# A change to a kernel

A Trainium2 kernel in raw Bass. Each change is traced through the code before it is run; then its result is given, and at the end why.

## The inputs

From the reference program:

~~~python
D_MODEL = 1024
BATCH = 1
SEQ = 256
DEPTH = 2
HEAD_DIM = 64
DIL_PAIRS = ((128, 1), (512, 4), (2048, 16))
N_DIL_GROUPS = len(DIL_PAIRS)
DIL_HEADS_PER_GROUP = 4
DIL_HEADS = N_DIL_GROUPS * DIL_HEADS_PER_GROUP
SB_HEADS = 4
DIL_WIDTH = DIL_HEADS * HEAD_DIM
SB_WIDTH = SB_HEADS * HEAD_DIM
DIL_OUT_WIDTH = DIL_HEADS_PER_GROUP * HEAD_DIM
N_BRANCHES = 2
IN_COLS = 3 * DIL_WIDTH + 3 * SB_WIDTH + N_BRANCHES * D_MODEL
D_FF = 2816
CONV_WIDTH = 3
ROPE_THETA = 500000.0
ROPE_DIM = HEAD_DIM // 4
Q_BLOCK = 128
NORM_EPS = 1e-5
MAX_POS_OFFSET = 4096
MASK_VALUE = -1e30
CHUNK = 64
N_MEM = 256
EPS = 1e-6
NEG_INF = -1e30
H_A = 8
DH_A = 64
D_LAT = 128
H_IDX = 8
DH_IDX = 64
TOPK_MAX = 256
H_B = 4
DH_B = 64
H_C = 16
H_C_KV = 2
G_C = H_C // H_C_KV
DH_C = 64
WINDOW = 128
WIN_CHUNKS = WINDOW // CHUNK
BAND = (WIN_CHUNKS + 1) * CHUNK
H_X = 4
DH_X = 64
D_FF_2 = 4 * D_MODEL
N_BUCKETS = 32
MAX_DIST = 1024
H_BIAS = H_A + H_B + H_C
N_EVEN = (DEPTH + 1) // 2
N_ODD = DEPTH // 2
def setup_inputs(seed=0):
    out = dict(first_inputs(seed))
    for name, value in second_inputs(seed + 1).items():
        if name != "x":
            out[name + "_2"] = value
    return out
def setup_inputs(seed=0):
    import zlib
    import numpy as np
    out = dict(_drawn_inputs(seed))
    spreads = {}
    factors = {'od_sinks_2': 8.0}
    for name, (base, spread) in spreads.items():
        noise = np.random.default_rng([zlib.crc32(name.encode()), seed]).standard_normal(out[name].shape)
        drawn = base * np.exp(spread * noise) if base else spread * noise
        out[name] = __import__('jax').numpy.asarray(drawn.astype(out[name].dtype))
    for name, factor in factors.items():
        out[name] = (out[name] * factor).astype(out[name].dtype)
    return out
~~~

## The kernel

This version passes the check below. Parts that the changes do not touch are left out, as marked.

~~~python
from contextlib import ExitStack
import concourse.bass as bass
import numpy as np
from concourse import mybir
F32 = mybir.dt.float32
F32R = mybir.dt.float32r
BF16 = mybir.dt.bfloat16
I32 = mybir.dt.int32
ALU = mybir.AluOpType
ACT = mybir.ActivationFunctionType
AX = mybir.AxisListType
P = 128
TT = 2
SEQ = TT * P
# ... lines 15 to 17 left out
HD = 64
# ... lines 19 to 48 left out
SCALE = HD ** -0.5
# ... lines 50 to 59 left out
C_ID, C_SBM, C_ADM, C_HOT, C_INV, C_ONE, C_TRI = 0, 128, 512, 768, 1280, 1288, 1416
# ... lines 61 to 158 left out
def packed_weights(inputs):
    parts = []
    for _, pieces in weight_jobs():
# ... lines 162 to 165 left out
def build_network(nc, a, out):
    plan = Plan()
    at = 0
    for key, pieces in weight_jobs():
        loads = []
        for _, _, _, kc, _, n in pieces:
# ... lines 172 to 225 left out
    with ExitStack() as ctx:
# ... lines 227 to 242 left out
        work = sb("work", [P, 4608])
# ... lines 244 to 258 left out
        ps = ctx.enter_context(nc.psum_tensor("ps", [P, 8, 512], F32))
        band_dram = nc.dram_tensor("band", [NBIAS, BAND_SKEW * (PITCH + 1) + PITCH], F32, kind="Internal").ap()
        ident = cst[:, C_ID:C_ID + P]
# ... lines 262 to 269 left out
        cand = region[:, 7040:7296], work[:, 2560:2816]
        up_a, up_as, up_b = (work[:, 512 * i:512 * i + 512] for i in range(3))
        rstd_row = work[:, 1536:1536 + SEQ]
        low_part = work[:, 4096:4608]
        cv = work[:, 2048:2560]
        sl = work[:, 2560:3072]
        ut = work[:, 3072:3584]
        junk = work[:, 3072:4096]
        junk2 = qT[:, 0:8, :].rearrange("p b n -> p (b n)")
        junk_act = work[:, 0:2048].rearrange("p (i n) -> p i n", i=4)
        ystep = work[:, 2048:4096].rearrange("p (t n) -> p t n", t=TT)
        rt = work[:, 0:1536].rearrange("p (i t h d) -> p i t h d", i=4, t=TT, h=24)
        turned_in = o_nat[:].rearrange("p t (k n) -> p (t k) n", n=SEQ)
        sum_rows = work[:, 1024:1024 + 2 * P]
        band_rows = gain_b[0:NBIAS, 0:BAND_W]
        uk_nat = work[:, 0:512].rearrange("p (b n) -> p b n", b=4)
        ukT = work[:, 512:1024].rearrange("p (b n) -> p b n", b=4)
        uv = work[:, 1024:1536]
        kdup = work[:, 1536:2048]
# ... lines 289 to 355 left out
        at_x = sem("at_x")
        at_joint = sem("at_joint")
        at_ya = sem("at_ya")
        at_yd = sem("at_yd")
        at_o = sem("at_o")
# ... lines 361 to 438 left out
        def dilated_units():
            us = []
            for qt in range(TT):
                nk = P * (qt + 1)
                for h in range(HG):
                    parts, pv = [], []
                    for g in range(NG):
# ... lines 446 to 448 left out
                        pv += [proj[:, s, 1536 + i * HD:1536 + i * HD + HD] for s in range(qt + 1)]
# ... lines 450 to 474 left out
        def dsa_heads():
            hs = []
            for i in range(HA):
                b = half(i)
                hs.append((lambda qt, i=i, b=b: qT[b:b + 64, 8 + i // 2, qt * P:qt * P + P],
                           lambda nk, i=i, b=b: qT[b:b + 64, 12 + i // 2, 0:nk], causal, band_of(i),
                           lambda s, i=i: proj[:, s, HD * i:HD * i + HD], 2 * HB + i, out_beside(i), True))
            return hs
        def odd_heads():
            hs = []
            for i in range(HC):
                b, kv = half(i), i // 8
                hs.append((lambda qt, i=i, b=b: qT[b:b + 64, i // 2, qt * P:qt * P + P],
                           lambda nk, kv=kv, b=b: qT[b:b + 64, 8 + kv, 0:nk], causal, band_of(i),
                           lambda s, kv=kv: proj[:, s, 1152 + HD * kv:1152 + HD * kv + HD], i, out_columns(i), False))
            return hs
        def cross_heads():
            hs = []
            for i in range(HX):
                b = half(i)
                hs.append((lambda qt, i=i, b=b: qT[b:b + 64, i // 2, qt * P:qt * P + P],
                           lambda nk, i=i, b=b: qT[b:b + 64, 2 + i // 2, 0:nk], lambda qt: SEQ, lambda qt, nk: None,
                           lambda s, i=i: kvn[:, s, 256 + HD * i:256 + HD * i + HD], i, lambda qt, i=i: (6 + qt, P * (i // 2)), False))
            return hs
        stages = []
        for l in range(DEPTH):
            stages.append((("dil", l), dilated_units()))
        for l in range(DEPTH):
            if l % 2 == 0:
                heads = even_heads() + dsa_heads()
            else:
                heads = odd_heads()
            us = [head_unit(qt, *h) for j in range(0, len(heads), 2) for qt in range(TT) for h in heads[j:j + 2]]
            stages.append((("even" if l % 2 == 0 else "odd", l), us))
            stages.append((("cross", l), [head_unit(qt, *h) for qt in range(TT) for h in cross_heads()]))
        first_unit, n_units = {}, 0
        units_of = {}
        for k, us in stages:
            for d in us:
                d["wide"] = us[-1]["w"] > SEQ
                d["narrow"] = d["wide"] and d["w"] < 512
                d["deep"] = k[0] == "cross"
                d["joint"] = k[0] == "even" and d["slot"] < 2 * HB
                d["pair"], d["at"] = (us.index(d) // 4, (0, P, 2 * P, 4 * P)[us.index(d) % 4]) if k[0] == "even" else (None, None)
                d["columns"] = k[0] in ("odd", "cross")
                d["across"] = d["columns"] or k[0] == "even" and not d["joint"]
                d["bank"] = (0, 2, 6, 0)[us.index(d) // 2] + us.index(d) % 2 if d["deep"] else None
            first_unit[k], units_of[k] = n_units, us
            n_units += len(us)
        copied_by = []
        n_copies = {"dve": 0, "act": 0}
        for k, us in stages:
            for i, d in enumerate(us):
                if d["wide"]:
                    eng = ("dve", "act")[i % 2] if i < len(us) - 1 else "dve"
                elif k[0] == "even":
                    eng = "act" if d["joint"] or d["qt"] else "dve"
                else:
                    eng = (("dve", "dve", "dve", "act") if d["deep"] else ("act", "dve", "dve", "dve"))[i // 2 % 4]
                n_copies[eng] += d["wide"] or i % (4 if d["joint"] else 2) == 0
                copied_by.append((eng, n_copies[eng]))
        n_joint = 2 * HB * TT // 2
        low_by_pool = sorted([2 * plan.jobs["w1", l, 1][0] + h for l in range(DEPTH) for h in range(2)] +
                             [2 * plan.jobs["wo", l][0] + 1 for l in range(DEPTH)] + [2 * plan.jobs["w1", l, 0][0] for l in range(DEPTH)])
        def wait_lo(eng, m):
            if m in low_by_pool:
                eng.wait_ge(lo_pool, low_by_pool.index(m) + 1)
# ... lines 542 to 597 left out
        def sbk(h):
            return work[:, 3072 + 384 * h:3072 + 384 * (h + 1)]
        def sba(h):
            return work[:, 1536 + 384 * h:1536 + 384 * (h + 1)]
# ... lines 602 to 605 left out
        def sbz(h):
            return work[:, 384 * h:384 * (h + 1)]
        def kdup2(tt, kv):
            return kdup[:, (2 * tt + kv) * P:(2 * tt + kv + 1) * P]
        def step_of(first, u, d):
            if d["pair"] is not None:
                at = 768 * (d["pair"] % 4) + d["at"]
                return work[:, at:at + d["w"]]
            at = first + (384 * (u % 4) if d["narrow"] else 768 * (u % 2) if d["wide"] else SEQ * (u % 4))
            return work[:, at:at + d["w"]]
        def slot_free(i):
            return 0 if i < 4 else 2 if i == 4 else i - 1
        def scores_of(u, d):
            if d["narrow"]:
                return ps[:, u % 4, 0:d["w"]]
            if d["wide"]:
                return ps[:, 2 * (u % 2):2 * (u % 2) + 2, :].rearrange("p b n -> p (b n)")[:, 0:d["w"]]
            if d["deep"]:
                return ps[:, d["bank"], 0:d["w"]]
            if d["pair"] is not None:
                wide_banks = (6, 2) if d["pair"] < 5 else (7, 3) if d["pair"] < 7 else (3, 6)
                return ps[:, (wide_banks if d["qt"] else (0, 1))[u % 2], 0:d["w"]]
            if d["columns"]:
                return ps[:, ((0, 1), (7, 3))[u // 2 % 2][u % 2], 0:d["w"]]
            return ps[:, u % 2, 0:d["w"]]
        def scores_pair(d):
            return ps[:, d["bank"]:d["bank"] + 2, 0:SEQ]
        def turned(u, d):
            if d["narrow"]:
                return scores_of(u, d)
            if d["wide"]:
                return ps[:, 4:6, :].rearrange("p b n -> p (b n)")[:, 0:d["w"]]
            if d["joint"]:
                return ps[:, 4 + d["pair"] % 2, P * d["qt"]:P * d["qt"] + d["w"]]
            at = d["w"] * (u % 2)
            return ps[:, 4 + u // 2 % 2, at:at + d["w"]]
        def pair_width(d):
            return 3 * P if d["joint"] else 2 * d["w"]
        def turned_pair(u, d):
            if d["joint"]:
                return ps[:, 4 + d["pair"] % 2, 0:pair_width(d)]
            return ps[:, 4 + u // 2 % 2, 0:pair_width(d)]
        def values_of(u, d, pair=False):
            if d["wide"]:
                at = 3072 + (384 * (u % 4) if d["narrow"] else 768 * (u % 2))
                return work[:, at:at + d["w"]]
            at = 3072 + 512 * (u // 2 % 3)
            if d["joint"]:
                at = 3072 + 3 * P * d["pair"]
                return work[:, at:at + pair_width(d)] if pair else work[:, at + P * d["qt"]:at + P * d["qt"] + d["w"]]
            if d["pair"] is not None:
                at = 3072 + 768 * (d["pair"] % 2) + SEQ * d["qt"]
            if pair:
                return work[:, at:at + pair_width(d)]
            at += d["w"] * (u % 2)
            return work[:, at:at + d["w"]]
        def bank_of(key):
            if key[0] == "qk2" and key[2] in (2, 3):
                return 2
            if key[0] == "qkx" and key[2] == 2:
                return 5
            if key[0] == "ox":
                return 2 + key[2]
            if key[0] == "y1" and key[2] == "b":
                return 6
            if key[0] == "o2" and key[1] % 2 and key[2] < 2:
                return (2, 0)[key[2]]
            if key[0] == "o2" and key[1] % 2 == 0 and key[2] >= 2:
                return (6, 2)[key[2] - 2]
            if key[0] == "xm":
                return ((4, 5, 0, 1), (0, 1, 2, 3))[key[2]][key[3]]
            if key[0] == "xx":
                return (4, 5, 0, 1)[key[2]]
            return 4 + plan.groups[key] % 2
        def odd_heads_at(g):
            return o_nat[:, g // 2, 512 * (g % 2):512 * (g % 2) + 512]
        def odd_spread(g):
            at = (1024, 2560)[g % 2]
            return work[:, at:at + 512]
        def dsa_heads_at(g):
            return o_nat[:, g, 0:512]
        def dsa_spread_at(g):
            return work[:, 768 * g:768 * g + 512]
        def pair_free(s):
            return 0 if s < 4 else 8 if s == 4 else 4 * (s - 1)
        def dsa_slots(g):
            return slice(2 * HB + 4 * g, 2 * HB + 4 * g + 4)
        def index_banks(key):
            _, _, qt, g = key
# ... lines 695 to 709 left out
        def _(sp):
            x_src = a["x"][0].rearrange("(t p) d -> p t d", p=P)
            first, second = plan.chunks[0][2], plan.chunks[1][2]
            h = HALF
            sp.dma_start(raw[:, 0, 0:512], first[:, 0:512]).then_inc(first_block_in, 16)
            sp.dma_start(turned_in[:, 1:4, :], a["x_turned"][:, 1:4, :]).then_inc(x_mid_turned_in, 16)
            sp.dma_start(raw[:, 0, 512:h], first[:, 512:h]).then_inc(first_half_in, 16)
            sp.dma_start(raw[:, 0, h:CH], first[:, h:CH]).then_inc(landed[0], 16)
# ... lines 718 to 721 left out
            for n in range(2, NCH):
# ... lines 723 to 725 left out
                if n == RAW + 2:
# ... lines 727 to 729 left out
                    sp.dma_start(work[0:NBUCKET, 3840:3840 + NBIAS], a["rel_bias_table_2"]).then_inc(rows_in, 16)
                    sp.dma_start(ident, a["cst"][:, C_ID:C_ID + P]).then_inc(ident_in, 16)
# ... lines 732 to 748 left out
        def _(pool):
# ... lines 750 to 763 left out
            def split_low(m):
                n, h = divmod(m, 2)
                kc, cols, _ = plan.chunks[n]
# ... lines 767 to 780 left out
            def spread_shares(l):
                pool.wait_ge(share_ready, l + 1)
                nc.gpsimd.tensor_copy(spread.rearrange("p (t h d) -> p t h d", t=TT, h=HG), rden[:, :, 0:HG].unsqueeze(3).to_broadcast([P, TT, HG, HD])
# ... lines 784 to 832 left out
            for l in range(DEPTH):
# ... lines 834 to 837 left out
                if l % 2 == 0:
# ... lines 839 to 843 left out
                    def spread_shares(g):
                        pool.wait_ge(dsa_weights, 2 * (l // 2) + g + 1)
                        pool.wait_ge(at_x, first_unit["even", l] + 4 * (5 + g))
                        nc.gpsimd.tensor_copy(dsa_spread_at(g).rearrange("p (t h d) -> p t h d", t=TT, h=HG),
                                              rden[:, :, dsa_slots(g)].unsqueeze(3).to_broadcast([P, TT, HG, HD])).then_inc(dsa_spread, 1)
# ... lines 849 to 856 left out
                else:
                    n_odd = HG * (l // 2)
                    def spread_weights(g):
# ... lines 860 to 862 left out
                        nc.gpsimd.tensor_copy(odd_spread(g).rearrange("p (t h d) -> p t h d", t=TT, h=HG),
                                              rden[:, :, HG * g:HG * g + HG].unsqueeze(3).to_broadcast([P, TT, HG, HD])).then_inc(shares_spread, 1)
                    spread_weights(0)
                    spread_weights(1)
                    for g in range(2):
                        blk = slice(2 * g, 2 * g + 2)
# ... lines 869 to 872 left out
                for k, key in enumerate(("y2", "yx", "ym")):
# ... lines 874 to 878 left out
                    if key == "yx":
# ... lines 880 to 882 left out
                        for tt in range(TT):
                            pool.wait_ge(cross_weights, TT * l + tt + 1)
                            nc.gpsimd.tensor_copy(cross_spread_at(tt).rearrange("p (h d) -> p h d", h=HX),
                                                  rden[:, tt, 0:HX].unsqueeze(2).to_broadcast([P, HX, HD])).then_inc(cross_spread, 1)
# ... lines 887 to 904 left out
        def _(pe):
            def half_chunk(n, h, hi, lo, k0, outs, first, final, stream=None, at=(0, 0), middle=None):
                kc, cols, _ = plan.chunks[n]
# ... lines 908 to 914 left out
                if 0 < m < HL:
                    for tt in range(TT):
                        for k in range(kh):
                            kx, rows_ = k0 + h * kh + k, slice(tt * P, tt * P + P)
                            for c0, w, bank in outs[tt]:
                                for a_part in (hi, lo):
                                    nc.tensor.matmul(ps[:, bank, 0:w], a_part[:, kx, rows_], wh[:, k, c0:c0 + w],
                                                     start=first and h == 0 and k == 0 and a_part is hi, stop=False)
                    wait_lo(pe, m)
                    for tt in range(TT):
                        for k in range(kh):
                            kx, rows_ = k0 + h * kh + k, slice(tt * P, tt * P + P)
                            for c0, w, bank in outs[tt]:
                                mm = nc.tensor.matmul(ps[:, bank, 0:w], hi[:, kx, rows_], wl[:, k, c0:c0 + w], start=False,
                                                      stop=final and h == 1 and k == kh - 1)
                        mm.then_inc(pe_out, 1)
                    if stream:
                        stream["turn_to"](place + stream["ahead"])
                    return
                for tt in range(TT):
                    rows_ = slice(tt * P, tt * P + P)
                    for k in range(kh):
                        kx = k0 + h * kh + k
                        for c0, w, bank in outs[tt]:
                            o = ps[:, bank, at[tt]:at[tt] + w]
                            nc.tensor.matmul(o, hi[:, kx, rows_], wh[:, k, c0:c0 + w], start=first and h == 0 and k == 0 and (tt == 0 or at[1] == 0),
# ... lines 941 to 943 left out
                        for c0, w, bank in outs[tt]:
                            o = ps[:, bank, at[tt]:at[tt] + w]
                            nc.tensor.matmul(o, hi[:, kx, rows_], wl[:, k, c0:c0 + w], start=False, stop=False)
                        for c0, w, bank in outs[tt]:
                            o = ps[:, bank, at[tt]:at[tt] + w]
                            mm = nc.tensor.matmul(o, lo[:, kx, rows_], wh[:, k, c0:c0 + w], start=False,
# ... lines 950 to 953 left out
                if stream:
                    stream["turn_to"](place + stream["ahead"])
            def turned_half(n, h, bank0, stream=None):
# ... lines 957 to 965 left out
                for k0 in range(0, kh, step):
                    if stream and k0:
                        stream["need"](place(2 * h + 1))
                    for f in range(2):
                        both, top = ps[:, bank0 + f, :], ps[:, bank0 + f, 0:SEQ]
                        w = slice(f * P, f * P + P)
# ... lines 972 to 979 left out
                        if stream and k0 == f == h == 0:
                            stream["turn_to"](3)
# ... lines 982 to 1006 left out
            def spread_row(key, l):
                pe.wait_ge(rstd_ready, rs_count[key, l])
                for tt in range(TT):
                    i = NORM[key, l]
                    mm = nc.tensor.transpose(ps[:, 0, tt * P:tt * P + P], rstd[:, i, tt:tt + 1].to_broadcast([P, P]), ident)
# ... lines 1012 to 1022 left out
            def column_chunk(n, hi, lo, k0, bank, first, inside=None, last=None):
                for c in range(2):
                    for h in range(2):
# ... lines 1026 to 1029 left out
                        for tt in range(TT):
                            xh, xl = (t[:, k0 + h, tt * P:tt * P + P] for t in (hi, lo))
                            o = ps[:, bank(tt, c), :]
                            nc.tensor.matmul(o, xh, wh, start=first and h == 0, stop=False)
# ... lines 1034 to 1061 left out
            def tall_job(key, hi, lo, k0, bank, first, final, between=None, stream=None, inside=None, last=None):
                ids = plan.jobs[key]
                for j, i in enumerate(ids):
# ... lines 1065 to 1067 left out
                    if key in by_columns and i == ids[-1]:
                        column_chunk(i, hi, lo, k0 + 2 * j, bank, first and j == 0, inside, last)
                        continue
                    outs = [[(0, 512, bank(tt, 0)), (512, 512, bank(tt, 1))] for tt in range(TT)]
                    for h in range(2):
                        half_chunk(i, h, hi, lo, k0 + 2 * j, outs, first and j == 0, final and j == len(ids) - 1, stream)
# ... lines 1074 to 1085 left out
            def turn_blocks(key, srcs):
                bank = group_bank(key)
                for j, src in enumerate(srcs):
                    mm = nc.tensor.transpose(bank[:, j * P:j * P + P], src, ident)
                mm.then_inc(pe_grp, 1)
            def spare(n, bank):
                for _ in range(n):
                    nc.tensor.matmul(ps[:, bank, :], ident_b[:], ident_b[:].unsqueeze(1).to_broadcast([P, 4, P]), start=True, stop=True)
            def stream(tag, l, src, ready, gs=(0, 1, 2, 3), spares=(0, 0, 0), ahead=2, each=False, rest=False, shares=None):
                turned, waited = [0], [0]
                def turn_to(i):
# ... lines 1097 to 1112 left out
                def need(i):
                    while waited[0] <= i:
                        turn_to(3 if rest and waited[0] == 1 else waited[0] + ahead - 1)
# ... lines 1116 to 1122 left out
                return dict(turn_to=turn_to, need=need, place=gs.index, ahead=ahead)
# ... lines 1124 to 1127 left out
            def attention_steps(key):
                us, u0 = units_of[key], first_unit[key]
                wide_units = us[-1]["w"] > SEQ
                def scores(i):
                    pair = [(u0 + i + j, us[i + j]) for j in range(2)]
                    if pair[0][1]["deep"]:
                        if i == 6:
                            pe.wait_ge(at_e, u0 + 2)
                    elif pair[0][1]["columns"]:
                        pe.wait_ge(at_t, u0 + max(i - 2, 0))
                    elif pair[0][1]["narrow"]:
                        if u0:
                            pe.wait_ge(at_t, u0)
                    elif u0 + i:
                        pe.wait_ge(at_t, u0 + i)
                        if wide_units and i == 4:
                            wait_copied(pe, u0 + 2)
                            wait_copied(pe, u0 + 3)
                    for (c0, n, q, k), (c1, _, q1, k1) in zip(pair[0][1]["parts"], pair[1][1]["parts"]):
                        m0 = nc.tensor.matmul(scores_of(*pair[0])[:, c0:c0 + n], q, k, start=True, stop=pair[0][1]["sel"] is None)
                        m1 = nc.tensor.matmul(scores_of(*pair[1])[:, c1:c1 + n], q1, k1, start=True, stop=pair[1][1]["sel"] is None)
                    if pair[0][1]["sel"] is not None:
                        m0, m1 = [nc.tensor.matmul(scores_of(u, d), ident_b[:], d["sel"], start=False, stop=True) for u, d in pair]
                    m0.then_inc(at_s, 1)
                    m1.then_inc(at_s, 1)
                def turn(i):
                    u, d = u0 + i, us[i]
                    pe.wait_ge(at_e, u + 1)
                    back = 4
                    if wide_units:
                        if not d["narrow"]:
                            wait_copied(pe, u - 1)
                    elif u >= back:
                        wait_copied(pe, u - back)
                    for b in range(d["w"] // P):
                        at = b * P
                        mm = nc.tensor.transpose(turned(u, d)[:, at:at + P], step_of(1536, u, d)[:, at:at + P], ident)
                    mm.then_inc(at_x, 1)
                def turn_joint(i):
                    u, d = u0 + i, us[i]
                    pe.wait_ge(at_joint, n_joint * (key[1] // 2) + i // 2 + 1)
                    if i >= 8:
                        wait_copied(pe, u - 8)
                    for b in range(d["w"] // P):
                        at = b * P
                        mm = nc.tensor.transpose(turned(u, d)[:, at:at + P], step_of(1536, u, d)[:, at:at + P], ident)
                    mm.then_inc(at_x, 2)
                def values(i):
                    u, d = u0 + i, us[i]
                    wait_copied(pe, u)
                    vw = d["pv"][0].shape[-1]
                    o = ps[:, d["o_bank"], d["o_col"]:d["o_col"] + vw]
                    for b, v in enumerate(d["pv"]):
                        mm = nc.tensor.matmul(o, values_of(u, d)[:, b * P:b * P + P], v, start=b == 0, stop=b == len(d["pv"]) - 1)
                    mm.then_inc(at_o, 2 if d["joint"] else 1)
                def column_values(i):
                    pair = [(u0 + i + j, us[i + j]) for j in range(2)]
                    for u, _ in pair:
                        wait_copied(pe, u)
                    n = len(us[i]["pv"])
                    for b in range(n):
                        for u, d in pair:
                            row = half(d["slot"])
                            mm = nc.tensor.matmul(ps[row:row + HD, d["o_bank"], d["o_col"]:d["o_col"] + P], d["pv"][b],
# ... lines 1192 to 1237 left out
            def memory_stream(l):
                return dict(turn_to=lambda i: None, need=lambda g: pe.wait_ge(mem_lo, 4 * l + g + 1), place=(0, 1, 2, 3).index, ahead=0)
# ... lines 1240 to 1242 left out
            for _ in range(WARM):
                nc.tensor.matmul(ps[:, 0, :], sel[:, 0:P], sel[:, 0:P].unsqueeze(1).to_broadcast([P, 4, P]), start=True, stop=True)
            def turn_bias():
# ... lines 1246 to 1248 left out
                nc.tensor.matmul(bank[0:NBIAS, :], work[0:NBUCKET, 3840:3840 + NBIAS], cst[0:NBUCKET, C_HOT:C_HOT + BAND_W],
                                 start=True, stop=True).then_inc(pe_grp, 1)
            sx = dict(turn_to=lambda i: None, need=lambda g: pe.wait_ge(x_lo, g + 1), place=(0, 1, 2, 3).index, ahead=0)
# ... lines 1252 to 1269 left out
            for l in range(DEPTH):
# ... lines 1271 to 1341 left out
                for h in range(0, HG, 2):
                    pe.wait_ge(sb_att, HG * l + h + 2)
                    def head_out(i, q0, q1):
                        return bank[i * HD:(i + 1) * HD, SEQ * (h // 2) + q0:SEQ * (h // 2) + q1]
                    def value(i, s):
                        return proj[:, s, 2816 + (h + i) * HD:2816 + (h + i + 1) * HD]
# ... lines 1348 to 1352 left out
                def turn_shares():
# ... lines 1354 to 1356 left out
                    for b in range(2):
                        for qt in range(TT):
                            mm = nc.tensor.transpose(bank[:, SEQ * b + P * qt:SEQ * b + P * qt + P], spread[:, SEQ * qt + P * b:SEQ * qt + P * b + P], ident)
# ... lines 1360 to 1378 left out
                _, turn_head, _ = attention_steps(("dil", l))
# ... lines 1380 to 1383 left out
                tall_job(("pa", l), mhi, mlo, 4, lambda tt, c: 4 + 2 * c + tt, True, True, last=lambda: sm["turn_to"](0))
                sm["turn_to"](1)
                sf = stream("xf", l, x, x_half(x_count("mix", l)), rest=True)
                wide_job(("out1", l, 0), mhi, mlo, [yb(0, 0), yb(1, 0)], stream=sm,
                         middles={1: lambda: sm["turn_to"](3)})
                wide_job(("out1", l, 1), mhi, mlo, [yb(0, 1), yb(1, 1)], before={2: lambda: sf["turn_to"](1)})
# ... lines 1390 to 1397 left out
                def down(b):
                    pe.wait_ge(ulo, NFB * l + b + 1)
                    tall_job(("down", l, b), mhi, mlo, 2 * (b % 4), lambda tt, c: yb(tt, c), b == 0, b == NFB - 1,
                             inside=(lambda: sx["turn_to"](1)) if l + 1 < DEPTH else None)
# ... lines 1402 to 1413 left out
            for l in range(DEPTH):
# ... lines 1415 to 1420 left out
                sx["turn_to"](1)
# ... lines 1422 to 1493 left out
                if even:
# ... lines 1495 to 1498 left out
                    _, turn, values = attention_steps(("even", l))
                    def scores(s):
                        fours = [(u0 + 4 * s + j, us[4 * s + j]) for j in range(4)]
                        for qt in range(TT):
                            pair = fours[2 * qt:2 * qt + 2]
                            pe.wait_ge(at_t, u0 + 4 * s - (0 if qt or not s else 2))
                            mms = []
                            for u, d in pair:
                                (_, _, q, k), = d["parts"]
                                mms.append(nc.tensor.matmul(scores_of(u, d), q, k, start=True, stop=d["sel"] is None))
                            if pair[0][1]["joint"]:
# ... lines 1510 to 1517 left out
                    so = stream("o2", l, o_nat, lambda h: pe.wait_ge(dsa_spread, 2 * (l // 2) + 2) if h else pe.wait_ge(diff_ready, TT * (l // 2 + 1)),
                                O2_GROUPS[0], shares=dsa_spread_at)
                    pe.wait_ge(ev_act, evs_act2(l, "in2", order[-2]))
                    scores(0)
                    in2_half(last, 0)
                    groups_at(99)
                    scores(1)
                    in2_half(last, 1)
                    taken("qkb", 3)
                    scores(2)
                    both_of(turn, 0)
                    in2_half(last, 2)
                    scores(3)
                    both_of(turn, 1)
                    in2_half(last, 3)
                    pe.wait_ge(sel_ready, TT)
                    scores(4)
                    both_of(turn, 2)
                    pe.wait_ge(ev_act, evs_act2(l, "in2", order[-1]))
                    scores(5)
                    both_of(turn, 3)
                    for s in range(4):
                        both_of(values, s)
                    scores(6)
                    both_of(turn, 4)
                    pe.wait_ge(diff_taken, TT * (l // 2) + 1)
                    scores(7)
                    both_of(turn, 5)
                    both_of(values, 4)
                    both_of(turn, 6)
                    both_of(values, 5)
                    both_of(turn, 7)
                    so["turn_to"](0)
                    both_of(values, 6)
                    so["turn_to"](1)
                    both_of(values, 7)
                else:
                    n_odd = HG * (l // 2)
                    def turn_weights(g):
                        pe.wait_ge(shares_spread, n_odd + g + 1)
                        if g == 0:
                            pe.wait_ge(heads_out, n_odd + 2)
                        if g == 1:
                            pe.wait_ge(at_t, first_unit["odd", l] + len(units_of["odd", l]) - 2)
                        s = odd_spread(g)
                        turn_blocks(("o2", l, g), [s[:, SEQ * qt + P * b:SEQ * qt + P * b + P] for b in range(2) for qt in range(TT)])
                    def need_heads(g):
                        if g == 1:
                            turn_weights(2)
                            turn_weights(3)
                        pe.wait_ge(heads_lo, n_odd + g + 1)
                    so = dict(turn_to=lambda i: None, need=need_heads, place=O2_GROUPS[1].index, ahead=0)
                    pe.wait_ge(grp_dve, plan.by_number[plan.groups["qk2", l, 4]][2])
                    taken("qk2", 1)
                    scores, turn, values = attention_steps(("odd", l))
                    n = len(units_of["odd", l])
                    def both_of(step, i):
                        step(i)
                        step(i + 2)
                    both_of(scores, 0)
                    in2_half(last, 2)
                    both_of(scores, 4)
                    both_of(turn, 0)
# ... lines 1581 to 1601 left out
                    half_chunk(plan.jobs["out2", l, 0][0], 0, mhi, mlo, 0, [[(0, 512, y2b(tt, 0))] for tt in range(TT)], True, False, so)
                    both_of(values, n - 4)
                wide_job(("out2", l, 0), mhi, mlo, [y2b(0, 0), y2b(1, 0)], stream=so, ks=O2_CHUNKS[l % 2], skip=l % 2)
# ... lines 1605 to 1607 left out
                sxx["turn_to"](0)
                memory_half(l, "k", 1, 2, middle=lambda: sxx["turn_to"](3))
                def query(tt, gs):
                    n = plan.jobs["wq", l][0]
                    for g in gs:
# ... lines 1613 to 1619 left out
                        rows_ = slice(tt * P, tt * P + P)
                        for k in (2 * g, 2 * g + 1):
                            nc.tensor.matmul(o, mhi[:, k, rows_], wh[:, k % 4, :], start=k == 0, stop=False)
                            m0 = nc.tensor.matmul(o, mhi[:, k, rows_], wl[:, k % 4, :], start=False, stop=False)
                            m1 = nc.tensor.matmul(o, mlo[:, k, rows_], wh[:, k % 4, :], start=False, stop=k == KD - 1)
                        if tt == 0:
                            sxx["turn_to"](g + 2)
# ... lines 1627 to 1654 left out
                def first_up():
                    def turn_to(tt, g):
# ... lines 1657 to 1661 left out
                    def high(step, tt, g, fs=(0, 1)):
                        m, (wh, _) = weights(step, g)
# ... lines 1664 to 1667 left out
                        rows_ = slice(tt * P, tt * P + P)
                        for f in fs:
                            both = ps[:, step_bank(step) + f, :].rearrange("p (i n) -> p i n", i=2)[:, :, rows_]
                            for k in (2 * g, 2 * g + 1):
                                nc.tensor.matmul(both, wh[:, k % 4, f * P:f * P + P], act2[:, k, :, rows_], start=k == 0 and tt == 0, stop=False)
                    def low_weights(step, g):
                        m, (_, wl) = weights(step, g)
# ... lines 1675 to 1682 left out
                    for g in range(3):
                        turn_to(0, g)
# ... lines 1685 to 1687 left out
                    turn_to(0, 3)
# ... lines 1689 to 1692 left out
                    turn_to(1, 0)
                    high(1, 0, 2)
                    high(0, 0, 3)
                    turn_to(1, 1)
                    high(1, 0, 3)
                    for g in range(4):
                        high(0, 1, g)
                        if g < 2:
                            turn_to(1, g + 2)
# ... lines 1702 to 1750 left out
        def _(act):
# ... lines 1752 to 1757 left out
            def split_half(m_last):
                while n_split[0] <= min(m_last, 2 * NCH - 1):
                    m = n_split[0]
                    n, h = divmod(m, 2)
                    kc, cols, _ = plan.chunks[n]
# ... lines 1763 to 1798 left out
            def loaded_hi(g, row, signal, first=None):
                ins = nc.scalar.activation(ahi[:, 2 * g, :], turned_in[:, 2 * g, :], ACT.Copy, scale=gains[:, 2 * g, row:row + 1])
                if first:
                    ins.then_inc(first, 1)
# ... lines 1803 to 1811 left out
            def attention(key, each=None):
                us, u0 = units_of[key], first_unit[key]
                n, wide_units = len(us), us[-1]["wide"]
                def exponents(i):
                    u, d = u0 + i, us[i]
                    act.wait_ge(at_t, u + 1)
                    if wide_units:
                        if u0 + slot_free(i):
                            act.wait_ge(at_x, u0 + slot_free(i))
                    elif key[0] == "odd":
                        act.wait_ge(at_x, u - 3)
                    s = d["slot"]
                    nc.scalar.activation(step_of(1536, u, d), step_of(0, u, d), ACT.Exp, scale=-1.0,
                                         bias=low[:, d["qt"], s:s + 1], accum_out=den[:, d["qt"], s:s + 1]).then_inc(at_e, 1)
                if key[0] == "odd":
                    for i in range(0, n + 4, 4):
# ... lines 1828 to 1831 left out
                        if j >= 0 and copied_by[u0 + j][0] == "act":
                            act.wait_ge(at_x, u0 + j + 2)
# ... lines 1834 to 1841 left out
                if wide_units:
                    def copied(j):
                        act.wait_ge(at_x, u0 + j + 1)
# ... lines 1845 to 1854 left out
                def copied(s):
                    i = 4 * s if us[4 * s]["joint"] else 4 * s + 2
                    act.wait_ge(at_x, u0 + 4 * s + 4)
# ... lines 1858 to 1894 left out
            for l in range(DEPTH):
# ... lines 1896 to 1910 left out
                for j in range(QKV1 // 512):
                    split_half(2 * plan.jobs["in1", l, j][-1] + 4)
                    scaled(("in1", l, j), ("x1", l), lambda tt: proj[:, tt, 512 * j:512 * j + 512], 512, [yb(0, j), yb(1, j)])
                    if l == 0 and j == 1:
                        take_bias()
                        act.wait_ge(ident_in, 16)
                        nc.scalar.copy(ident_b[:], ident).then_inc(ident_b_ready, 1)
# ... lines 1918 to 2002 left out
            for l in range(DEPTH):
# ... lines 2004 to 2088 left out
                else:
                    n_odd = HG * (l // 2)
                    def sink_share(part):
                        heads = slice(8 * part, 8 * part + 8)
                        act.wait_ge(sink_arg, part + 1)
                        nc.scalar.activation(small[:, 12:14, heads], small[:, 14:16, heads], ACT.Exp).then_inc(sink_exp, 1)
                    def take_heads(g):
                        act.wait_ge(at_o, first_unit["odd", l] + 8 * (g + 1))
# ... lines 2097 to 2124 left out
                    attention(("odd", l), each=odd_between)
# ... lines 2126 to 2167 left out
                for i, d in enumerate(us):
                    u = u0 + i
                    act.wait_ge(at_t, u + 1)
                    act.wait_ge(at_x, u - 3)
                    s = d["slot"]
                    nc.scalar.activation(step_of(1536, u, d), scores_of(u, d), ACT.Exp, scale=-1.0,
                                         bias=low[:, d["qt"], s:s + 1], accum_out=den[:, d["qt"], s:s + 1]).then_inc(at_e, 1)
                def copied(p):
                    u, d = u0 + 2 * p, us[2 * p]
                    act.wait_ge(at_x, u + 2)
# ... lines 2178 to 2236 left out
        def _(dve):
# ... lines 2238 to 2248 left out
            def split_half(m_last):
                while n_split[0] <= min(m_last, 2 * NCH - 1):
# ... lines 2251 to 2255 left out
                    kc, cols, _ = plan.chunks[n]
# ... lines 2257 to 2273 left out
            def stream_lo(tag, l, hi, lo, row=None, gs=range(4), col=None):
                for g in gs:
# ... lines 2276 to 2278 left out
                    at = slice(2 * g, 2 * g + 2)
# ... lines 2280 to 2312 left out
            def attention(key, before=None, each=None):
                us, u0 = units_of[key], first_unit[key]
                n, wide_units = len(us), us[-1]["wide"]
                def joined(i):
# ... lines 2317 to 2322 left out
                    for j in (0, 2):
                        e0, e1 = (step_of(1536, u + j + k, us[i + j + k]) for k in range(2))
                        nc.vector.scalar_tensor_tensor(out=e0, in0=e1, scalar=rden[:, j // 2, s + 1:s + 2], in1=e0, op0=ALU.mult, op1=ALU.add).then_inc(at_joint, 1)
                def biased(i):
# ... lines 2327 to 2331 left out
                    elif key[0] == "odd":
                        dve.wait_ge(at_e, u - 3)
                    else:
                        dve.wait_ge(at_x, u0 + max(4 * (d["pair"] - 3), 0))
                    s = d["slot"]
                    nc.vector.tensor_tensor_reduce(out=step_of(0, u, d), in0=scores_of(u, d), in1=d["bias"], scale=1.0,
                                                   scalar=nsink[:, s:s + 1] if key[0] == "odd" else 3e38, op0=ALU.add, op1=ALU.min,
                                                   accum_out=low[:, d["qt"], s:s + 1]).then_inc(at_t, 1)
                if key[0] == "odd":
                    for i in range(0, n + 4, 4):
# ... lines 2342 to 2349 left out
                        for j in (i - 4, i - 2):
                            if j >= 0 and copied_by[u0 + j][0] == "dve":
                                dve.wait_ge(at_x, u0 + j + 2)
# ... lines 2353 to 2356 left out
                if wide_units:
                    def copied(j):
                        dve.wait_ge(at_x, u0 + j + 1)
# ... lines 2360 to 2370 left out
                def copied(s):
                    i = 4 * s
                    dve.wait_ge(at_x, u0 + i + 2)
# ... lines 2374 to 2385 left out
            def norm_out(key, first, n, dst, ended, sums=True, outputs=True):
                us, u0 = units_of[key], first_unit[key]
                d = us[first]
# ... lines 2389 to 2391 left out
                if sums and key[0] == "odd":
# ... lines 2393 to 2396 left out
                if outputs:
                    nc.vector.tensor_tensor(dst, ps[:, bank, col:col + n * HD].rearrange("p (h d) -> p h d", d=HD),
                                            r.unsqueeze(2).to_broadcast([P, n, HD]), ALU.mult).then_inc(o_ready, 1)
            def heads_of(t, tt, c0, n, d=HD):
# ... lines 2401 to 2437 left out
            for l in range(DEPTH):
# ... lines 2439 to 2466 left out
                def gate_out(c, tiles=range(TT)):
                    at = slice(GC * c, GC * (c + 1))
# ... lines 2469 to 2477 left out
                for j in range(QKV1 // 512):
                    split_half(2 * plan.jobs["in1", l, j][-1] + 5)
                    if j == 2:
# ... lines 2481 to 2485 left out
                        qk = proj[:, :, 0:1536].rearrange("p t (h d) -> p t h d", d=HD)
# ... lines 2487 to 2676 left out
            def finish_first_block(tiles):
                for tt in tiles:
                    for c in range(2):
                        cs = slice(512 * c, 512 * c + 512)
# ... lines 2681 to 2683 left out
            def add_normed(key, l, jobs, mid=None, banks=yb, before_second=None):
# ... lines 2685 to 2687 left out
                def gain(c, tt):
                    product(jobs[c], tt, c)
                    dve.wait_ge(ss_ready, n_sq[0] - 3 + 2 * c + tt)
                    cs = slice(512 * c, 512 * c + 512)
# ... lines 2692 to 2709 left out
                add(slice(0, 256))
                add(slice(256, 512))
                if mid:
                    mid()
                add(slice(512, D))
                dve.wait_ge(x_ready, x_count(key, l))
            def last_tiles(key, l, job):
# ... lines 2717 to 2720 left out
                def gain(tt, c):
                    product(job, tt, c)
                    dve.wait_ge(ss_ready, n_sq[0] - 3 + 2 * tt + c)
                    cs = slice(512 * c, 512 * c + 512)
# ... lines 2725 to 2738 left out
                add(0, slice(0, D)).then_inc(x_ready, 1)
# ... lines 2740 to 2744 left out
                for c in range(2):
                    add(1, slice(512 * c, 512 * c + 512)).then_inc(x_ready, 1)
                dve.wait_ge(x_ready, x_count(key, l))
            for l in range(DEPTH):
# ... lines 2749 to 2777 left out
                def latent_sums():
                    dve.wait_ge(ev_act, evs_act2(l, "in2", 2))
                    kd = kdup[:, 0:256].rearrange("p (t i d) -> p t i d", t=TT, i=2)
                    nc.vector.tensor_copy(kd, proj[:, :, 1152:1216].unsqueeze(2).to_broadcast([P, TT, 2, HD])).then_inc(kdup_ready, 1)
# ... lines 2782 to 2822 left out
                def odd_keys():
                    dve.wait_ge(ev_act, evs_act2(l, "in2", 2))
                    kd = kdup.rearrange("p (t k i d) -> p t k i d", t=TT, k=2, i=2)
                    for tt in range(TT):
                        ins = nc.vector.tensor_copy(kd[:, tt], proj[:, tt, 1024:1152].rearrange("p (k d) -> p k d", d=HD).unsqueeze(2)
                                                    .to_broadcast([P, 2, 2, HD]))
# ... lines 2829 to 2862 left out
                        if s < 18:
                            split_half(n0 + min(s + 3, last + 3))
                        even_step(s)
                        split_half(n0 + min(s + 3, last + 3))
                    else:
                        odd_step(s)
                        split_half(n0 + min(s + 3, last + 3))
                split_half(n0 + last + 3)
                if even:
                    nlam = small[:, 7, 2:3]
                    n0 = 2 * plan.jobs["out2", l, 0][0]
                    def diff_out(qt):
                        dve.wait_ge(at_o, first_unit["even", l] + 4 * HB - 2 + 2 * qt)
                        r, total = (t[:, qt, 0:2 * HB].rearrange("p (h m) -> p h m", m=2)[:, :, 0] for t in (rden, den))
                        link(nc.vector.reciprocal(r, total))
                        nc.vector.tensor_tensor(heads_of(o_nat, qt, 512, HB, P), ps[:, (6, 2)[qt], :].rearrange("p (h d) -> p h d", d=P),
                                                r.unsqueeze(2).to_broadcast([P, HB, P]), ALU.mult).then_inc(diff_taken, 1)
                    def diff_total(qt):
                        dve.wait_ge(diff_sq, TT * (l // 2) + qt + 1)
                        total = small[:, 2 + qt, 0:HB]
                        link(nc.vector.tensor_reduce(total, heads_of(o_nat, qt, 0, HB, P), AX.X, ALU.add))
                        nc.vector.tensor_scalar(total, total, P * EPS2, None, ALU.add).then_inc(diff_sum, 1)
                    def even_before(s):
                        if s == 6:
                            dsa_shares(0)
                            diff_out(0)
                            diff_out(1)
                        if s == 7:
                            diff_total(0)
                        if s == 8:
                            dsa_shares(1)
                    def even_between(s):
                        if s == 0:
                            dve.wait_ge(lam_exp, 1)
                            link(nc.vector.tensor_tensor(nlam, small[:, 7, 1:2], small[:, 7, 0:1], ALU.subtract))
                            link(nc.vector.tensor_scalar(nlam, nlam, -LAM_INIT, None, ALU.add))
                        if s == 5:
                            split_half(n0)
                        if s == 7:
                            diff_total(1)
                    def dsa_shares(g):
                        dve.wait_ge(at_e, first_unit["even", l] + 4 * HB + 8 * (g + 1))
                        nc.vector.reciprocal(rden[:, :, dsa_slots(g)], den[:, :, dsa_slots(g)]).then_inc(dsa_weights, 1)
                    def dsa_scale(g):
                        key = ("o2", l, g)
                        group_ready(dve, key)
                        dve.wait_ge(dsa_out, 2 * (l // 2) + g + 1)
                        nc.vector.tensor_tensor(dsa_heads_at(g), group_bank(key), dsa_heads_at(g), ALU.mult).then_inc(grp_dve, 1)
                    def dsa_low(g):
                        dve.wait_ge(dsa_hi, 2 * (l // 2) + g + 1)
                        nc.vector.tensor_tensor(blocks(mlo, 2 * g), dsa_heads_at(g), blocks(mhi, 2 * g).bitcast(F32), ALU.subtract).then_inc(dsa_lo, 1)
                    attention(("even", l), even_before, even_between)
                    split_half(n0 + 1)
                    stream_lo("o2", l, mhi, mlo, gs=(2,), col=sub_col)
                else:
                    n_odd = HG * (l // 2)
                    def sink_args(part):
                        heads = slice(8 * part, 8 * part + 8)
                        dve.wait_ge(at_t, first_unit["odd", l] + 16 * (part + 1))
                        nc.vector.tensor_tensor(small[:, 14:16, heads], low[:, :, heads], nsink[:, heads].unsqueeze(1).to_broadcast([P, TT, 8]),
                                                ALU.subtract).then_inc(sink_arg, 1)
                    def weights(part):
                        heads = slice(8 * part, 8 * part + 8)
                        r = rden[:, :, heads]
                        dve.wait_ge(at_e, first_unit["odd", l] + 16 * (part + 1))
                        dve.wait_ge(sink_exp, part + 1)
                        link(nc.vector.tensor_tensor(r, den[:, :, heads], small[:, 12:14, heads], ALU.add))
                        nc.vector.reciprocal(r, r).then_inc(weights_ready, 1)
                    def scale_heads(g):
                        key = ("o2", l, g)
# ... lines 2933 to 2960 left out
                    attention(("odd", l), each=odd_between)
# ... lines 2962 to 2998 left out
                def copied(p):
                    u, d = u0 + 2 * p, us[2 * p]
                    dve.wait_ge(at_x, u + 2)
# ... lines 3002 to 3022 left out
                def gain(tt, c):
                    wait_cross_out(dve, l, tt, c)
                    dve.wait_ge(ss_ready, first_square + 2 * tt + c + 1)
                    cs = slice(512 * c, 512 * c + 512)
# ... lines 3027 to 3031 left out
                def add(tt, c):
                    cs = slice(512 * c, 512 * c + 512)
# ... lines 3034 to 3140 left out
~~~

## The check

Each version is built for the chip and then run in the instruction-level simulator with its race detector on. The run must end, and the outputs must be finite and agree with the reference within bounds. A version can fail by a data race, a semaphore race, a deadlock, NaN or inf, wrong values, a read of memory that it has not written, or a refusal by the build. The simulator fills memory that was never written with NaN and refuses most reads of bytes that still belong to an earlier tile. The race detector takes semaphore waits and drains, with what follows from them, as order. Queue order serves between TensorE's matmuls and transposes, except in the row-tile case below; on another engine it does not order a compute instruction's write after an earlier compute instruction's read, whatever the distance. It also counts as data races, when nothing orders them, two engines on one PSUM bank and 32-partition quadrant, reads included; two matmuls from different row tiles of one tiling mode into one bank and quadrant; and two Pool instructions in which different Q7 cores both read or both write the same 16 partitions, the cores being counted from each operand's start partition. A wait on an engine's compute instruction covers its earlier compute instructions. Most reads of SBUF or PSUM bytes last written under another tensor's name are refused, padding included.

## Change 1, to the kernel above

~~~diff
--- before.py
+++ after.py
@@ -509,6 +509,7 @@
             stages.append((("cross", l), [head_unit(qt, *h) for qt in range(TT) for h in cross_heads()]))
         first_unit, n_units = {}, 0
         units_of = {}
+        key_of = [k[0] for k, us in stages for _ in us]
         for k, us in stages:
             for d in us:
                 d["wide"] = us[-1]["w"] > SEQ
@@ -639,11 +640,21 @@
                 return ps[:, 4 + d["pair"] % 2, P * d["qt"]:P * d["qt"] + d["w"]]
             at = d["w"] * (u % 2)
             return ps[:, 4 + u // 2 % 2, at:at + d["w"]]
+        def turned_at(u, d):
+            first = (P if key_of[u] == "odd" else SEQ) * (u // 2 % 2)
+            return first, d["w"] // 2
+        def turned_by_rows(u, d, b, f):
+            first, w = turned_at(u, d)
+            at = first + w * (u % 2) + HD * b
+            return ps[:, 4 + f, at:at + HD]
         def pair_width(d):
             return 3 * P if d["joint"] else 2 * d["w"]
         def turned_pair(u, d):
             if d["joint"]:
                 return ps[:, 4 + d["pair"] % 2, 0:pair_width(d)]
+            if d["columns"]:
+                first, w = turned_at(u, d)
+                return ps[:, 4:6, first:first + 2 * w].rearrange("p f (b j) -> p f b j", j=HD)
             return ps[:, 4 + u // 2 % 2, 0:pair_width(d)]
         def values_of(u, d, pair=False):
             if d["wide"]:
@@ -655,6 +666,8 @@
                 return work[:, at:at + pair_width(d)] if pair else work[:, at + P * d["qt"]:at + P * d["qt"] + d["w"]]
             if d["pair"] is not None:
                 at = 3072 + 768 * (d["pair"] % 2) + SEQ * d["qt"]
+            if pair and d["columns"]:
+                return work[:, at:at + pair_width(d)].rearrange("p (b f j) -> p f b j", f=2, j=HD)
             if pair:
                 return work[:, at:at + pair_width(d)]
             at += d["w"] * (u % 2)
@@ -1159,6 +1172,13 @@
                             wait_copied(pe, u - 1)
                     elif u >= back:
                         wait_copied(pe, u - back)
+                    if d["columns"]:
+                        for b in range(d["w"] // P):
+                            for f in range(2):
+                                rows_ = slice(HD * f, HD * f + HD)
+                                mm = nc.tensor.transpose(turned_by_rows(u, d, b, f), step_of(1536, u, d)[rows_, b * P:b * P + P], ident[rows_, rows_])
+                        mm.then_inc(at_x, 1)
+                        return
                     for b in range(d["w"] // P):
                         at = b * P
                         mm = nc.tensor.transpose(turned(u, d)[:, at:at + P], step_of(1536, u, d)[:, at:at + P], ident)
~~~

### Trace

1. Hunks in order.
 - `key_of`: a Python list giving each unit's stage name.
 - `turned_at` and `turned_by_rows`: for "odd" and "cross" units, transposed weights go to `ps[:, 4 + f, ...]`, 64 columns per block and row half.
 - `turned_pair`: for `d["columns"]` it is a view over banks 4 and 5 together.
 - `values_of(pair=True)`: the matching view of `work`, split as (b f j).
 - `turn`: each 128x128 transpose becomes two from 64-partition halves, with one `at_x` increment on the last.

2. Are the names and indices sound? `key_of` is built from the same `stages` that number the units, so `key_of[u]` exists for every global u. `d["columns"]` is set in the loop before any engine body uses it. Closed by `d["columns"] = k[0] in ("odd", "cross")`.

3. Do the column ranges overlap or overflow? The odd order is two heads at qt=0, then two at qt=1, so pair widths alternate 128, 256. Pair 0 has first=0, w=64, so each bank holds columns 0:128. Pair 1 has first=128, w=128, columns 128:384. Pair 2 returns to 0:128. Cross units have w=256 and first=0 or 256, so the columns are 0:256 and 256:512. All fit in 512 fp32. Two neighbouring pairs never share bytes.

4. Is the layout right? For block b and half f, input rows 64f:64f+64 and 128 columns give a [128, 64] output. In PSUM it sits at first + w*(u%2) + 64b of bank 4+f. The `work` view puts (b, f, j) at 128b + 64f + j. Unit 1 begins at w/2 columns in each bank, which is the next b index. For odd pair 1, b runs 0..3: two blocks of each unit, filling 512 columns of `work`. `values_of(u, d)[:, b*P:b*P+P]` reads the same order as before. The values agree.

5. Are the operands legal? Input and identity both start at partition 64f. `ident[rows_, rows_]` is the 64x64 diagonal block. The output spans 128 partitions in one bank. fp32 transposes write the input dtype. Nothing printed is refused.

6. Can the two row tiles collide? Half f=0 uses row tile 0 and bank 4; half f=1 uses row tile 64 and bank 5. The Trainium skill's PSUM page forbids different row tiles in one bank and quadrant. Here the half fixes the bank, for every b and u, so within these transposes the rule holds. The increment on the last f=1 transpose also covers the f=0 ones, because the TensorE page has matmuls completing in program order.

7. What happened to the bank alternation? Formerly `ps[:, 4 + u // 2 % 2, ...]` placed pair p in bank 4 and pair p+1 in bank 5. Now every pair touches both banks. The wait in `turn` is unchanged: `back = 4`, then `wait_copied(pe, u - back)`. For unit u that asks for the copy of pair p-2 only. Question: what keeps the copy of pair p-1 away from the transposes of pair p?

8. Odd stage, first trip. `both_of(turn, 0)` issues step(0) then step(2): pair 0, then pair 1 (any wrapper making a pair of turns lies in lines left out). Pair 0 is copied by "act" (`("act","dve","dve","dve")[i // 2 % 4]`). ACT's loop has `act.wait_ge(at_x, u0 + j + 2)`, which is u0+2 for j=0. `exponents` for unit 7 waits `at_x >= u - 3` = u0+4. If all four exponents of the group precede the copy, pair 1 has been turned before pair 0 is read. The order lines 1828 to 1831 are left out, so this first meeting may be closed by that wait.

9. Odd stage, middle trip. Pairs 2 and 3 (units 4 to 7) are copied by DVE. In the trip i=8 DVE takes j=4 and j=6, with `dve.wait_ge(at_x, u0 + j + 2)`. For j=4 this is u0+6, satisfied once units 4 and 5 are turned. The earlier `biased` of unit 11 waits `at_e >= u - 3` = u0+8. That means exponent 7 is done, and exponent 7 itself needed only at_x >= u0+4. Neither wait covers the turns of units 6 and 7. On the other side, turn(6) waits `at_e >= u0+7` and the copy of unit 2, which is pair 1. Neither covers the copy of pair 2.

10. So DVE may read banks 4 and 5, columns 0:128 (pair 2), while PE writes the same banks, columns 128:384 (pair 3). Might a PE `values` wait stand between them? `both_of` runs step(i) and step(i+2) adjacently, so turns of pairs 2 and 3 are issued back to back if the middle loop, left out, keeps that helper. Before the change these were bank 4 against bank 5.

11. Cross stage. The engines are dve, dve, dve, act, and `d["deep"]` units are also columns. DVE's `copied(p)` for p=0 waits `dve.wait_ge(at_x, u + 2)` = u0+2 and reads both banks. PE's turn of unit 2 waits at_e >= u0+3 and the copy of unit u0-2, a previous stage's. Neither names the copy of pair 0. Again a left-out values step could part them. The same exposure repeats for pairs 1 and 2.

12. Do disjoint columns help? No. The PSUM page says a different address in the same bank and quadrant still collides, and the check counts two engines there as a data race, reads included. All 128 partitions are used on both sides, so every quadrant is shared.

13. Could it hang? Each turn still raises `at_x` by 1 and no wait was added or removed. `n_copies` is unchanged. Counts close.

14. Weighing: data, shapes and row-tile placement hold. The double buffering was by bank and is now by columns only, while `wait_copied(pe, u - back)` still looks two pairs back. The forecast is a bank conflict between PE transposes of one pair and the DVE or ACT copy of the pair before, in odd or cross attention. The doubt left is a stricter order in the hidden loops.

Verdict before the run: it fails with a data race (chance of passing: 7 in 100).

### Result

The version failed with a data race.

~~~text
PsumBankConflict: PSUM bank conflict (core 0): PE WRITE(ps) and the earlier DVE READ(ps) both use PSUM bank 4, partitions 0-31, and nothing orders them: the earlier instruction is DVE instruction #967 and engine PE is only synchronized with DVE instructions through #965.
Prior Instruction I-13943 : DVE TensorCopy wait:S[at_o]>=44 out=[dt.float32@work_set+3072:[[4608, 128], [64, 2], [128, 4], [1, 64]]] in=[dt.float32@ps_set+2048:[[4096, 128], [512, 2], [1, 256]]]  update:S[at_yd]++1
Current Instruction I-6335 :  PE Matmult wait:S[at_ya]>=14 out=[dt.float32@ps_set+2304:[[4096, 128], [1, 64]]] in=[dt.float32@cst_set:[[1288, 64], [1, 64]], dt.float32@work_set+2048:[[4608, 64], [1, 128]]] start_tensor_calc=True stop_tensor_calc=True is_transpose=True tile_size=(64, 128) tile_position=(0, 0) 
~~~

## Trying a fix

Step 11 found it: DVE #967 is cross pair 0's copy (ps_set+2048, at_o 44 = 48-4); PE's ps_set+2304 is unit 50 in bank 4, whose at_ya>=14 belongs to unit 46's copy. Odd pairs share steps 8-10's slip, and their ACT and DVE copies would meet too.

~~~diff
--- before.py
+++ after.py
@@ -532,5 +532,5 @@
                     eng = "act" if d["joint"] or d["qt"] else "dve"
                 else:
-                    eng = (("dve", "dve", "dve", "act") if d["deep"] else ("act", "dve", "dve", "dve"))[i // 2 % 4]
+                    eng = "act" if d["deep"] and i // 2 % 4 == 3 else "dve"
                 n_copies[eng] += d["wide"] or i % (4 if d["joint"] else 2) == 0
                 copied_by.append((eng, n_copies[eng]))
@@ -1167,5 +1167,5 @@
                     u, d = u0 + i, us[i]
                     pe.wait_ge(at_e, u + 1)
-                    back = 4
+                    back = 2 if d["columns"] and (d["deep"] or i % 4 < 2) else 4
                     if wide_units:
                         if not d["narrow"]:
@@ -2370,5 +2370,5 @@
                         for j in (i - 4, i - 2):
                             if j >= 0 and copied_by[u0 + j][0] == "dve":
-                                dve.wait_ge(at_x, u0 + j + 2)
+                                dve.wait_ge(at_x, u0 + i)
                                 dve.wait_ge(at_o, u0 + j - 4)
                                 nc.vector.tensor_copy(values_of(u0 + j, us[j], True), turned_pair(u0 + j, us[j])).then_inc(at_yd, 1)
~~~

Cross turns wait for the preceding pair's copy. Odd turns go in fours: DVE copies both pairs after all four turns, and the next four wait for those copies. One copying engine avoids ACT against DVE in banks 4 and 5. `n_copies` follows the new owner. Waiting inside each odd four could deadlock with DVE's new `dve.wait_ge(at_x, u0 + i)`, so it is avoided. Left-out loop order, fixed copy counts or a later odd-stage fault remain the risks. Chance of passing: 72 in 100.

The patched version passed the check.

The run confirms that the patched order passes the check; it was not run on a chip. The patch cures the fault and keeps the row-half transposes. It gives up the overlap of a copy with the next turns, and ACT's share of the odd copies. The three hunks were tested only together, so neither the odd hunks nor the forecast deadlock, which rests on left-out loop order, is proven singly.

## Why change 1 failed

The rule goes by bank and 32-partition quadrant, not by column. It is in the Trainium skill's PSUM page and in the check. Before the change `ps[:, 4 + u // 2 % 2, ...]` kept neighbouring pairs in different banks, so a wait two pairs back was enough. The same page says such an overlap raises `PSUM_COLLISION` and mostly corrupts the read, so a chip is exposed too (not run).

The trace in hindsight. Step 11 decided it, with step 7's question and step 12's rule.

Step 3 is false in "Two neighbouring pairs never share bytes". The last odd pair (units 86 and 87) takes columns 128:384 and the first cross pair of layer 1 (units 88 and 89) takes 0:256, so both use 128:256 of each bank. In the patched version the turn of unit 88 waits for the copy of unit 86.

The failing run settles step 11's doubt about a left-out values step for cross pair 0. Steps 8 to 10 rest on left-out loops, and no run showed the odd-stage conflict that they suspect; the patched version puts waits there. They do not name a second one: ACT's copy of an odd pair 0 and DVE's copy of pair 1 would read the same two banks.

To carry over. When a change spreads one pair's PSUM output over both banks of a double buffer, check whether the producer's wait still looks two pairs back, and whether two engines copy neighbouring pairs with nothing ordering their copies; disjoint columns do not separate two engines in the same bank and quadrant.
